# A change to a kernel

A Trainium2 kernel in raw Bass. Each change is traced through the code before it is run; then its result is given, and at the end why.

## The inputs

From the reference program:

~~~python
D_MODEL = 1024
BATCH = 1
SEQ = 256
DEPTH = 2
GRID_W = 64
CTX_LEN = 256
N_EVEN = (DEPTH + 1) // 2
N_ODD = DEPTH // 2
HEAD_DIM = 64
ATTN_HEADS = (D_MODEL // 2) // HEAD_DIM
ATTN_KV_HEADS = ATTN_HEADS // 4
ATTN_GROUP = ATTN_HEADS // ATTN_KV_HEADS
WINDOW = 128
ATTN_BLOCK = 128
ROPE_BASE = 10000.0
HGRN_EXPAND = 128
HGRN_WIDTH = D_MODEL // 2
HGRN_HEADS = HGRN_WIDTH // HGRN_EXPAND
HGRN_DK = HGRN_EXPAND
HGRN_DV = HGRN_EXPAND
CHUNK = 64
RET_HEADS = 4
RET_DK = D_MODEL // RET_HEADS
RET_DV = 2 * RET_DK
RET_BASE = 10000.0
FFN_HIDDEN = -(-8 * D_MODEL // (3 * 256)) * 256
A_Q = ATTN_HEADS * HEAD_DIM
A_KV = ATTN_KV_HEADS * HEAD_DIM
EVEN_PARTS = (('a_q', A_Q), ('a_k', A_KV), ('a_v', A_KV), ('b_q', HGRN_WIDTH), ('b_ff', HGRN_WIDTH),
              ('b_fb', HGRN_WIDTH), ('b_i', HGRN_WIDTH), ('b_g', HGRN_WIDTH))
EVEN_IN = A_Q + 2 * A_KV + 5 * HGRN_WIDTH
EVEN_OUT = A_Q + HGRN_HEADS * HGRN_DV
ODD_OUT = RET_HEADS * RET_DV
EPS = 1e-6
DN_HEADS = 8
def setup_inputs(seed=0):
    out = dict(first_inputs(seed))
    for name, value in second_inputs(seed + 1).items():
        if name != "x":
            out[name + "_2"] = value
    return out
def setup_inputs(seed=0):
    import zlib
    import numpy as np
    out = dict(_drawn_inputs(seed))
    spreads = {}
    factors = {'norm_g': 4.031,
     'attn_qk_norm_g': 8.0,
     'attn_sink': 8.0,
     'hgrn_out_norm_g': 8.0,
     'hgrn_lb': 8.0,
     'norm_mix_2': 4.818,
     'dn_norm_2': 7.643,
     'swa_q_norm_2': 8.0,
     'swa_k_norm_2': 8.0,
     'swa_sinks_2': 3.885,
     'norm_ffn_2': 3.041,
     'ffn_conv_b_2': 5.245}
    for name, (base, spread) in spreads.items():
        noise = np.random.default_rng([zlib.crc32(name.encode()), seed]).standard_normal(out[name].shape)
        drawn = base * np.exp(spread * noise) if base else spread * noise
        out[name] = jnp.asarray(drawn.astype(out[name].dtype))
    for name, factor in factors.items():
        out[name] = (out[name] * factor).astype(out[name].dtype)
    return out
~~~

## The kernel

This version passes the check below. Parts that the changes do not touch are left out, as marked.

~~~python
from contextlib import ExitStack
import numpy as np
import concourse.bass as bass
from concourse import mybir
F32 = mybir.dt.float32
I32 = mybir.dt.int32
U8 = mybir.dt.uint8
ALU = mybir.AluOpType
ACT = mybir.ActivationFunctionType
AXX = mybir.AxisListType.X
P = 128
D = 1024
# ... lines 13 to 82 left out
class Plan:
    def __init__(self):
        self.jobs, self.tiles, self.parts = 0, 0, 0
        self.pairs_used, self.downs = 0, 0
        self.landed, self.released, self.lands = [], [], {}
        self.job, self.tile, self.own = {}, {}, {}
        self.slab_tile = []
        self.who, self.bank, self.before, self.last = "", [], [], {}
        self.pool, self.turn = (0, 1, 2, 3), 0
    def start(self, stage):
        self.job[stage], self.tile[stage], self.own[stage] = self.jobs, self.tiles, []
    def add(self, stage, engine):
        b = self.pool[self.turn % len(self.pool)]
        self.turn += 1
        self.own[stage].append(self.jobs)
        self.who += engine
        self.bank.append(b)
        self.before.append(self.last.get(b))
        self.last[b] = self.jobs
        self.jobs += 1
    def use_banks(self, *pool):
        self.pool, self.turn = pool, 0
    def emptied(self, engine, jobs):
        return self.who[:jobs].count(engine)
    def following(self, engine, n):
        return self.who.find(engine, n)
    def free_jobs(self, stage, n, engine="A"):
        self.start(stage)
        for _ in range(n):
            self.add(stage, engine)
    def weights(self, stage, jobs_per_tile, engine="A"):
        self.start(stage)
        for n in jobs_per_tile:
            for j in range(n):
                self.add(stage, engine[j % len(engine)])
            self.tile_used()
    def ring_used(self, kind, n, halves):
        which = ("tile", self.tiles // 2 % RING) if halves == 2 else ("half", self.tiles % (2 * RING))
        self.lands[which] = self.lands.get(which, 0) + 96
        for _ in range(halves):
            self.landed.append((which, self.lands[which]))
            self.released.append((kind, n))
            self.tiles += 1
    def tile_used(self):
        self.ring_used("job", self.jobs, 2)
    def part_used(self):
        self.parts += 1
        self.ring_used("part", self.parts, 2)
    def sevens(self, up, down):
        self.start(up)
        for _ in range(KF):
            self.pairs_used += 1
            self.ring_used("pair", self.pairs_used, 1)
        self.start(down)
        for p in range(4):
            for c in range(len(CHUNKS)):
                if c < len(CHUNKS) - 1:
                    self.parts += 1
                    self.ring_used("part", self.parts, 1)
                else:
                    self.downs += 7
                    self.ring_used("down", self.downs, 1)
    def slab_tiles(self, stage, n):
        self.start(stage)
        for _ in range(n):
            self.part_used()
    def pairs(self, stage, groups, after=None):
        self.start(stage)
        for p in range(4):
            for g in range(groups):
                if g < groups - 1:
                    self.part_used()
                else:
                    self.add(stage, "V")
                    self.add(stage, "V")
                    self.tile_used()
            if after and p:
                self.free_jobs(f"{after}{p - 1}", 1)
# ... lines 161 to 170 stand in the diff
UNITS, PER_ROUND, SLOTS = 32, 8, 51
CAT_SLOT, PARTS = 35, (36, 37, 38, 40, 42, 45, 48, 49)
def heads_at(slot):
    return [(h, slot - PER_ROUND * (h + 1)) for h in range(HG) if 0 <= slot - PER_ROUND * (h + 1) <= 3 * PER_ROUND]
def units_out(slot):
    lag = 4 if slot < UNITS else 3
    return [o for o in ([slot - 4, slot - 3] if slot == UNITS else [slot - lag]) if 0 <= o < UNITS]
def fill_at(slot):
    return [] if slot >= UNITS else [divmod(3 * (slot % PER_ROUND) + n, KD) for n in range(3)]
def block_order(use):
    return (0, 2, 4, 6, 1, 3, 5, 7) if use % 2 or use == 2 else range(KD)
def mod_conds(g):
    return 2 if g < 4 else 1
def make_plan():
    a = Plan()
    a.slab_tiles("modA", 2)
    a.free_jobs("xT", KD)
    a.slab_tiles("modA2", 2)
    a.free_jobs("norm0", 1)
    def tiles(where, stages, engine="A"):
        job = 0
        for name, jobs in stages:
            a.start(name)
            for n in jobs:
                for left in range(n, 0, -1):
                    a.add(name, engine[(n - left) % len(engine)])
                    if left == 1:
                        a.tile_used()
                    job += 1
    tiles("even", (("even_q", [4]),))
    a.free_jobs("even_k", 4)
    a.free_jobs("even_v", 4)
    tiles("even", (("even_bi", [4]), ("even_bg", [4])))
    a.free_jobs("even_qkT", 2 * NT)
    a.use_banks(0, 1)
    for slot in range(SLOTS):
        for h, t in heads_at(slot):
            if t == 15:
                a.free_jobs(f"hg_o{h}", 1)
        for j, k in fill_at(slot):
            if (j, k) == (0, 0):
                a.start(f"head{slot // PER_ROUND}")
            if k == 0:
                a.add(f"head{slot // PER_ROUND}", "A")
            if (j, k) == (2, KD - 1):
                a.tile_used()
        if slot == CAT_SLOT:
            a.free_jobs("att_catT", KD // 2)
            a.start("even_out_a")
        if slot in PARTS:
            a.add("even_out_a", "V")
            if slot == PARTS[-1]:
                a.tile_used()
    a.use_banks(2, 3, 0, 1)
    a.free_jobs("hg_catT", KD // 2)
    a.weights("even_out", [KD], "V")
    first = a.tile["even_q"]
    a.slab_tile = [first] * 4 + [first + 2] * 6 + [first + 4] * 4 + [first + 8] * 2
    a.free_jobs("norm1", 1)
    a.sevens("ffn0", "down0")
    a.slab_tile += [a.tile["ffn0"] + q - 1 for q in range(KF) for _ in range(up_slabs(q))]
    a.slab_tile += [a.tile["down0"] + n for n in range(4 * len(CHUNKS)) for _ in range(DOWN_SLABS[n])]
    a.free_jobs("norm2", 1)
    a.start("ret_v")
# ... lines 235 to 241 stand in the diff
    a.free_jobs("norm3", 1)
    a.sevens("ffn1", "down1")
    assert len(a.slab_tile) == KD * (len(MOD_GROUPS) - 1)
    for l in range(2):
        a.free_jobs(f"norm@{l}", 1)
        a.weights(f"swa_q@{l}", [2, 2])
        a.free_jobs(f"swa_k@{l}", 2)
        a.free_jobs(f"swa_v@{l}", 2)
        a.weights(f"dn_in@{l}", [4] * 6, "V")
        a.free_jobs(f"swa_qkT@{l}", 6)
        a.start(f"dn_z@{l}")
        a.start(f"dn_cum@{l}")
        a.add(f"dn_z@{l}", "A")
        a.add(f"dn_z@{l}", "A")
        a.add(f"dn_cum@{l}", "V")
        a.tile_used()
        a.add(f"dn_z@{l}", "A")
        a.add(f"dn_z@{l}", "A")
        a.tile_used()
        a.free_jobs(f"swa_oT@{l}", KD)
        a.weights(f"swa_out@{l}", [2, 2])
        a.weights(f"gate_b@{l}", [2, 2])
        a.weights(f"gate_a@{l}", [2, 2])
        a.free_jobs(f"dn_oT@{l}", KD)
        a.weights(f"dn_out@{l}", [2, 2], "V")
        a.free_jobs(f"mergeT@{l}", KD)
        a.weights(f"w_o@{l}", [4, 4], "V")
        a.free_jobs(f"norm_ffn@{l}", 1)
        a.sevens(f"up@{l}", f"down@{l}")
    return a
def need(eng, sem, value):
    if isinstance(value, int) and value <= 0:
        return
    eng.wait_ge(sem, value)
def since(eng, sem, before, n):
    if n > 0:
        eng.wait_ge(sem, before + n)
class Chain:
    def __init__(self, eng, sem):
        self.eng, self.sem, self.n = eng, sem, 0
    def link(self, ins):
        self.n += 1
        ins.then_inc(self.sem, 1)
        self.eng.wait_ge(self.sem, self.n)
class Cursor:
    def __init__(self):
        self.n = 0
    def next(self):
        self.n += 1
        return self.n - 1
def first_then_second_block(nc, a, out):
    pl = make_plan()
    DEPTH2 = a["w_in_2"].shape[0]
    with ExitStack() as ctx:
        def sb(name, shape, dt=F32):
            return ctx.enter_context(nc.sbuf_tensor(name, shape, dt))
        def sem(name):
            return ctx.enter_context(nc.semaphore(name))
        x = sb("x", [P, 2, KD, 256])
        hT = sb("hT", [P, KD, NT * P])
        ring = sb("ring", [P, RING, WT])
        gate = sb("gate", [P, 2, D])
        fconst = sb("fconst", [P, F_WIDTH])
        bconst = sb("bconst", [P, 2048], U8)
        vcols = sb("vcols", [P, 256])
        modc = sb("modc", [P, 4, 2, 48])
        mb = sb("mb", [P, 2, 2, 48])
        ab = sb("ab", [P, 8, 2, KD])
        mod_w = sb("mod_w", [P, 2, 2048])
        mod_rows = sb("mod_rows", [P, 512])
        brow, pcols = sb("brow", [P, 288]), sb("pcols", [P, 216])
        cond = sb("cond", [P, KD, 32])
        st = sb("st", [P, 512])
        erow = sb("erow", [P, 264])
# ... lines 316 to 386 left out
        def rv_sums(pair):
            return [view(8192 + 2048 * pair + 512 * j, 4, P) for j in range(4)]
# ... lines 389 to 417 left out
        dz, sga = view(6144, 2, 1024), x[:, 0, :, :].rearrange("p a b -> p (a b)").rearrange("p (t n) -> p t n", t=2)
        B0 = 8192
        dL, dT, dTT, dQ, dY = ([view(B0 + 1024 * j + 512 * c, 4, 128) for c in range(2)] for j in range(5))
        t_in, t_st = view(B0 + 5120, 4, 128), view(B0 + 5632, 4, 128)
        t_g, kdec, kbe = view(B0 + 6144, 4, 128), view(B0 + 6656, 4, 128), view(B0 + 7168, 4, 128)
        dS, nwT, qdec, o_t = (view(B0 + 7680 + 512 * j, 4, 128) for j in range(4))
        vb = [view(17920, 4, 128), gate[:, 1, 0:512].rearrange("p (h t) -> p h t", h=4)]
        vn = [view(22784 + 512 * c, 4, 128) for c in range(2)]
        l2_sq, l2_rs = view(B0, 2, 512), view(B0 + 1024, 2, 512)
        srope = sb("srope", [P, 2, 16])
        prow = sb("prow", [P, 2, P])
        o_ts = [o_t, gate[:, 0, 0:512].rearrange("p (h e) -> p h e", h=4)]
        dab = st[:, 328:360].rearrange("p (t n) -> p t n", t=2)
        pos_i = sb("pos_i", [P, 2], I32)
        ident_in, masks_in = sem("ident_in"), sem("masks_in")
        const_in, rows_in, x_in, even_in = sem("const_in"), sem("rows_in"), sem("x_in"), sem("even_in")
        lrow_in, lbc_in, pos_in = sem("layer_rows_in"), sem("layer_bcast_in"), sem("positions_in")
        dtab_in = [sem("dtab0_in"), sem("dtab1_in")]
        mod_in = [sem("mod0_in"), sem("mod1_in")]
        mod_used, mod_red, mod_sb, mod_t, mod_c = sem("mod_slabs_used"), sem("mod_summed"), sem("mod_rows_sb"), sem("mod_cols_ps"), sem("mod_cols_sb")
        out_stored = sem("out_stored")
        w_in = [sem(f"weights{s}_in") for s in range(RING)]
        h_in = [sem(f"half_weights{s}_in") for s in range(2 * RING)]
        w_part = sem("weights_partly_used")
        small_in, even_kv_in = sem("small_weights_in"), sem("even_key_value_weights_in")
        st_ws, st_ts = sem("st_weight_sums"), sem("st_input_sums")
        st_p1, st_p6, st_p7, st_p2, st_x, st_z = (sem(f"st_{n}") for n in (
            "product1", "product6", "product7", "product2", "x_full", "z_full"))
        st_p1s, st_u2s, st_u3s, st_g0, st_g1 = (sem(f"st_{n}") for n in ("p1_copied", "u2_copied", "u3_copied", "gate0", "gate1"))
        st_c00, st_c11, st_c10, st_ff = (sem(f"st_{n}") for n in ("gate0_sum", "up1_sum", "up0_sum", "block_done"))
        st_d, st_dt, st_e = sem("st_down_product"), sem("st_down_copied"), sem("st_down_emptied")
        par_ps, par_sb = sem("params_ps"), sem("params_sb")
        rv_s, rv_t = sem("rv_input_sums"), sem("rv_weight_sums")
        rv_p1, rv_p6, rv_p7, rv_p2, rv_x, rv_z = (sem(f"rv_{n}") for n in (
            "product1", "product6", "product7", "product2", "x_full", "z_full"))
        rv_p1s, rv_u2s, rv_u3s = sem("rv_p1_copied"), sem("rv_u2_copied"), sem("rv_u3_copied")
        rv_c00, rv_c01, rv_c11, rv_c10 = (sem(f"rv_{n}") for n in ("c00", "c01", "c11", "c10"))
        st_tap, st_cv = sem("st_conv_started"), sem("st_conv_done")
        out_ps, out_sb = sem("out_ps"), sem("out_sb")
        acc_full, acc_a, acc_v = sem("acc_full"), sem("acc_emptied_by_scalar"), sem("acc_emptied_by_vector")
        vcol_ps, vcol_sb, cond_e, cond_ready = sem("vcol_ps"), sem("vcol_sb"), sem("cond_e"), sem("cond_ready")
        dve_chain, act_chain = sem("dve_chain"), sem("act_chain")
        setup_done = sem("setup_done")
        ang_ready, rope_ready = sem("ang_ready"), sem("rope_ready")
        norm_sq, norm_add, norm_rs = sem("norm_squares"), sem("norm_added"), sem("norm_rs")
        norm_h, h_ready = sem("norm_scaled"), sem("h_ready")
        merged = sem("merged")
        qk_ss, qk_rs, qk_ready = sem("qk_ss"), sem("qk_rs"), sem("qk_ready")
        att_s, att_m, att_p, att_t, att_pt, att_o, att_d = (sem(f"att_{n}") for n in (
            "scores", "shifted", "probs", "transposed", "pt_copied", "out_ps", "out_done"))
        lb_x, lb_e = sem("lb_x"), sem("lb_e")
        hg_in, hg_f, hg_lf, hg_cum, hg_e, hg_prod = (sem(f"hg_{n}") for n in ("in", "f", "logf", "cum", "exps", "products"))
        hg_kt, hg_kts, hg_s, hg_ss, hg_u, hg_st = (sem(f"hg_{n}") for n in (
            "kd_ps", "kd_sb", "scores_ps", "scores_sb", "updates", "states"))
        hg_osq, hg_ors, cat_ready = sem("hg_out_ss"), sem("hg_out_rs"), sem("cat_ready")
        ff_silu = sem("ff_silu")
        ret_rope, ret_s, ret_p, ret_o, ret_rs, ret_n = (sem(f"ret_{n}") for n in (
            "roped", "scores", "weighted", "out_ps", "rstd", "normed"))
        lcol_ps, lcol_sb = sem("layer_cols_ps"), sem("layer_cols_sb")
        dc_silu = sem("dn_silu")
        l2_sqd, l2_ps, l2_rsd, l2_done = sem("l2_sq"), sem("l2_ps"), sem("l2_rs"), sem("l2_done")
        gb_x, gb_e, gc_in, gc_sb, gc_e = (sem(f"dn_{n}") for n in (
            "gate_x", "gate_e", "g", "cum_sb", "cum_e"))
        tg_in, tg_ps, dec_in, dec_e = sem("dn_tri_g"), sem("dn_cum_rows"), sem("dn_decay_in"), sem("dn_decay")
        kq_ps, l_ready, kv_ps, kv_sb = sem("dn_kk_qk"), sem("dn_triangle"), sem("dn_kv_ps"), sem("dn_kv_sb")
        inv_y, inv_ys, inv_t, inv_d = (sem(f"inv_{n}") for n in ("y_ps", "y_sb", "t_ps", "t_sb"))
        dz_ready, mix_ready = sem("dn_z_ready"), sem("mix_gates_ready")
        fin_n = sem("dn_fin_read")
        fin_ps, fin_sb, dn_rs, dn_o = sem("dn_fin_ps"), sem("dn_fin_sb"), sem("dn_out_rs"), sem("dn_out_done")
        def wcols(w, lo, hi):
            return w.rearrange("(k p) n -> p k n", p=P)[:, :, lo:hi]
        block = ctx.enter_context(nc.Block())
        @block.sync
        def _(sp):
# ... lines 492 to 498 stand in the diff
                    if i in first_tile and t < first_tile[i]:
                        return
                    if i >= 2 and pl.slab_tile[i - 2] > t - 2 * RING:
                        return
                    if i >= 2:
                        sp.wait_ge(mod_used, i - 1)
                    layer, g = MOD_GROUPS[1 + i // KD]
                    w = a["mod_w"][layer] if layer < 2 else a["w_ada_2"][layer - 2]
                    k = i % KD
                    sp.dma_start(mod_w[:, i % 2, :], w[P * k:P * (k + 1), 2048 * g:2048 * g + 2048]).then_inc(
                        mod_in[i % 2], 16)
                    slab.next()
            def load(*parts, halves=2):
                t = tile.n
                tile.n += halves
                load_slabs(t)
                for n in range(max(0, t - 2 * RING), max(0, t - 2 * RING + halves)):
                    kind, count = pl.released[n]
                    sp.wait_ge(released[kind], count)
                width = at = sum(q.shape[2] for q in parts)
                first = 2048 * (t % 2)
                for p in reversed(parts):
                    k, n = p.shape[1], p.shape[2]
                    at -= n
                    dst = ring[:, t // 2 % RING, first:first + k * width].rearrange("p (k n) -> p k n", k=k)[:, :, at:at + n]
                    signal = w_in[t // 2 % RING] if halves == 2 else h_in[t % (2 * RING)]
                    sp.dma_start(dst, p).then_inc(signal, 96 // len(parts))
            for t in range(4):
                load(wcols(a["mod_w"][0], 0, 2048)[:, 2 * t:2 * t + 2, :])
            ew = a["even_w_in"][0]
            load(wcols(ew, 0, 512))
            sp.dma_start(ekv_w, wcols(ew, 512, 768)).then_inc(even_kv_in, 16)
            for lo in (2304, 2816):
                load(wcols(ew, lo, lo + 512))
            for h in range(HG):
                load(*(wcols(ew, lo + P * h, lo + P * h + P) for lo in (1280, 1792, 768)))
            for h in range(2):
                load(wcols(a["even_w_out"][0][512 * h:512 * h + 512, :], 0, D))
            def up_pairs(w):
                for b in range(KF):
                    load(wcols(w, P * b, P * b + P), wcols(w, FF + P * b, FF + P * b + P), halves=1)
            def down_chunks(w):
                for p in range(4):
                    at = 0
                    for n in CHUNKS:
                        load(wcols(w[P * at:P * (at + n), :], 256 * p, 256 * p + 256), halves=1)
                        at += n
            def down(w_down, groups):
                for p in range(4):
                    at = 0
                    for n in groups:
                        load(wcols(w_down[P * at:P * (at + n), :], 256 * p, 256 * p + 256))
                        at += n
            def layer_rows(l):
                for dst, src in (
                    (prow[0:96, 0, :], a["dn_conv_2"][l].rearrange("k (b p) -> (k b) p", p=P)),
                    (prow[96:104, 0, :], a["norm_mix_2"][l:l + 1].rearrange("o (b p) -> (o b) p", p=P)),
                    (prow[104:112, 0, :], a["norm_ffn_2"][l:l + 1].rearrange("o (b p) -> (o b) p", p=P)),
                    (prow[0:66, 1, :], a["ffn_conv_2"][l].rearrange("k (b p) -> (k b) p", p=P)),
                    (prow[66:88, 1, :], a["ffn_conv_b_2"][l:l + 1].rearrange("o (b p) -> (o b) p", p=P)),
                ):
                    sp.dma_start(dst, src).then_inc(lrow_in, 16)
                at = 0
                for name in ("dn_dt_bias_2", "dn_a_log_2", "swa_q_norm_2", "swa_k_norm_2", "swa_sinks_2", "dn_norm_2"):
                    n = a[name].shape[1]
                    sp.dma_start(brow[:, at:at + n], a[name][l:l + 1].to_broadcast([P, n])).then_inc(lbc_in, 16)
                    at += n
            up_pairs(a["ffn_w_in"][0])
            down_chunks(a["ffn_w_out"][0])
            for c in (4, 5, 6, 7, 0, 1, 2, 3, 8, 9, 10, 11):
                load(wcols(a["odd_w_in"][0], 512 * c, 512 * c + 512))
            down(a["odd_w_out"][0], (16,))
            def small_weights(l):
                if l:
                    sp.wait_ge(acc_full, pl.own[f"swa_v@{l - 1}"][-1] + 1)
# ... lines 574 to 599 left out
            assert tile.n == pl.tiles and slab.n == len(pl.slab_tile)
# ... lines 601 to 606 left out
        def _(pe):
            job, tile, summed, own, filling = Cursor(), Cursor(), Cursor(), Cursor(), Cursor()
# ... lines 609 to 635 left out
            def bank():
                n = job.next()
# ... lines 638 to 642 left out
            def stage(name):
                assert (job.n, tile.n) == (pl.job[name_of(name)], pl.tile[name_of(name)]), name
# ... lines 645 to 649 left out
            def by_token(tiles, width, src=hT, where=None, w=None):
                w = weights(width) if w is None else w
                for i in tiles:
# ... lines 653 to 657 left out
                    ins.then_inc(acc_full, 1)
                    mod_after(where)
            def by_feature(blocks, lo, hi, where=None):
                w = weights(P * blocks)
                for f in range(blocks):
# ... lines 663 to 667 left out
                    ins.then_inc(acc_full, 1)
                    mod_after(where)
            def fill(n, src, tiles):
                for _ in range(n):
# ... lines 672 to 679 left out
                    if k == KD - 1:
                        ins.then_inc(acc_full, 1)
            def down(src, groups, width, ready, after=lambda p: None):
                for p in range(4):
                    banks = [bank() for _ in range(PAIR)]
                    at = 0
                    for g, n in enumerate(groups):
                        w = weights(256, n)
                        for f, b in enumerate(banks):
# ... lines 689 to 693 left out
                            if g == len(groups) - 1:
                                ins.then_inc(acc_full, 1)
                        if g < len(groups) - 1:
                            ins.then_inc(w_part, 1)
                        at += n
                    after(p)
            def transposed(src, tiles, blocks=1, first=0, last=KD):
                for k in range(first * blocks, last * blocks, blocks):
# ... lines 702 to 706 left out
                    ins.then_inc(acc_full, 1)
# ... lines 708 to 712 left out
            def mod_tiles(name, first):
                stage(name)
                for k in (first, first + 2):
                    w = weights(2048, 2)
                    mod_slab(w[:, 0, :], k)
                    mod_slab(w[:, 1, :], k + 1).then_inc(w_part, 1)
# ... lines 719 to 738 left out
            def mod_after(where):
                if where:
                    job_ = own.next()
                    if job_ - 1 in MOD_SUM_AFTER.get(where, ()):
                        mod_turn()
                    if job_ in MOD_SUM_AFTER.get(where, ()):
# ... lines 745 to 748 left out
            def norm(use, width, name):
# ... lines 750 to 754 left out
                nc.tensor.matmul(b[:, 0:width], ones, n_sq[1][:, 0:width], start=False, stop=True).then_inc(acc_full, 1)
# ... lines 756 to 796 left out
            by_token(BOTH, 512, where="even")
            pe.wait_ge(even_kv_in, 16)
            for v in range(2):
                by_token(BOTH, P, where="even", w=ekv_w[:, :, P * v:P * (v + 1)])
            for _ in range(2):
                by_token(BOTH, 512, where="even")
            stage("even_qkT")
            for i in BOTH:
# ... lines 805 to 808 left out
                ins.then_inc(acc_full, 1)
                b = bank()
                nc.tensor.transpose(b[:, 0:P], qk_p[i][:, 512:640], ident).then_inc(acc_full, 1)
# ... lines 812 to 848 left out
            def outputs(h):
                assert job.n == pl.job[f"hg_o{h}"]
# ... lines 851 to 863 left out
                ins.then_inc(acc_full, 1)
# ... lines 865 to 878 left out
            def out_block(w, f, first):
# ... lines 880 to 882 left out
                ins.then_inc(acc_full, 1)
            for slot in range(SLOTS):
# ... lines 885 to 891 left out
                for j, kk in fill_at(slot):
# ... lines 893 to 898 left out
                    if kk == KD - 1:
                        ins.then_inc(acc_full, 1)
# ... lines 901 to 926 left out
                if slot == PARTS[0]:
                    done("att_catT", KD // 2)
                    part = out_half("even_out_a", 0)
                if slot in PARTS:
                    next(part)
# ... lines 932 to 951 left out
            def seven_products(f, use, width, up_name, down_name, ffT, mods=False, params=None, final=False):
# ... lines 953 to 955 left out
                emptied(job.n)
# ... lines 957 to 996 left out
                def product3(q):
# ... lines 998 to 1000 left out
                    product(z_(q), A[q][1][1], T4, False, True, more=True).then_inc(st_z, 1)
# ... lines 1002 to 1024 left out
                for n in range(4 * len(CHUNKS)):
# ... lines 1026 to 1047 left out
                    if last:
                        ins.then_inc(st_d, 1)
# ... lines 1050 to 1057 left out
                    if last:
                        ins.then_inc(st_d, 1)
# ... lines 1060 to 1068 left out
                    if last:
                        ins.then_inc(st_d, 1)
# ... lines 1071 to 1078 left out
                    if last:
                        ins.then_inc(st_d, 1)
# ... lines 1081 to 1088 left out
                    if last:
                        ins.then_inc(st_d, 1)
# ... lines 1091 to 1096 left out
                    if last:
                        ins.then_inc(st_d, 1)
# ... lines 1099 to 1105 left out
                    product(where[3], a_[1][1], t4, first, last).then_inc(st_d if last else w_part, 1)
# ... lines 1107 to 1114 left out
            def retention_values(use):
                stage("ret_v")
                emptied(job.n)
                fresh[0] = None
                h = by_parity(hT)
                A = [[[h[:, :, e, 256 * pair + P * i:256 * pair + P * (i + 1)] for e in range(2)] for i in range(2)]
                     for pair in range(2)]
# ... lines 1122 to 1157 left out
                def product4(q):
# ... lines 1159 to 1161 left out
                    product(x_(q), rv_sums(q % 2)[3], B[q // 2][1][1], False, True, more=True).then_inc(rv_x, 1)
                def product3(q):
                    pe.wait_ge(rv_t, 4 * (q // 2) + 4)
                    pe.wait_ge(rv_c11, q + 1)
                    product(z_(q), A[q % 2][1][1], rv_weight_sums(q // 2)[2], False, True, more=True).then_inc(rv_z, 1)
# ... lines 1167 to 1172 left out
                for q in range(1, units):
# ... lines 1174 to 1180 left out
                    mod_after("odd")
# ... lines 1182 to 1184 left out
                mod_after("odd")
# ... lines 1186 to 1195 left out
            for lo in (256, 256, 0, 0):
                by_feature(4, lo, 512, where="odd")
            for _ in range(4):
                by_token(LAT, 512, where="odd")
# ... lines 1200 to 1228 left out
            down(roT, (16,), 256, lambda b: None)
            norm(3, 256, "norm3")
            seven_products(1, 3, 256, "ffn1", "down1", ffT2, params=0)
            for l in range(DEPTH2):
# ... lines 1233 to 1243 left out
                for i in range(2):
                    pe.wait_ge(qk_ready, l * 2 + (NT + i + 1))
                    for j2 in range(2):
# ... lines 1247 to 1250 left out
                        ins.then_inc(acc_full, 1)
                    b = bank()
                    nc.tensor.transpose(b[:, 0:P], s_p[:, i, 1024:1152], ident).then_inc(acc_full, 1)
# ... lines 1254 to 1264 left out
                def between(u):
                    if u == 15:
# ... lines 1267 to 1270 left out
                        nc.tensor.matmul(cum[:, 16:24], ones, dg_[:, 0, :], start=True, stop=True).then_inc(acc_full, 1)
# ... lines 1272 to 1385 left out
                seven_products(2 + l, 5 + 2 * l, 256, "up", "down", ffT2, params=l + 1 if l + 1 < DEPTH2 else None,
                               final=l + 1 == DEPTH2)
            assert job.n == pl.jobs and tile.n == pl.tiles
        @block.scalar
        def _(act):
            job, summed, own = Cursor(), Cursor(), Cursor()
# ... lines 1392 to 1413 left out
            def evac(dst, width, func=ACT.Copy, rows_=P, shape=None, first=0, signal=True, **kw):
                if first == 0:
                    job.now = pl.following("A", job.n)
                    job.n = job.now + 1
                    act.wait_ge(acc_full, job.now + 1)
                src = acc[0:rows_, pl.bank[job.now], first:first + width]
# ... lines 1420 to 1426 left out
            def stage(name):
                assert pl.following("A", job.n) == pl.following("A", pl.job[name_of(name)]), name
# ... lines 1429 to 1432 left out
            def mod_turn():
                g = turned[0]
                layer, part = MOD_GROUPS[g]
                act.wait_ge(mod_t, g + 1)
                cols = mx[:, 2 + (g >= 3), :].rearrange("p (q c r) -> p c q r", q=4, c=4)
                for j in range(2 if g < 4 else 1):
                    ins = nc.scalar.activation(
                        modc[:, layer, j, 16 * part:16 * part + 16].rearrange("p (c q) -> p c q", c=4),
# ... lines 1441 to 1447 left out
            def mod_after(where):
                job_ = own.next()
                if job_ - 1 in MOD_SUM_AFTER.get(where, ()):
                    mod_turn()
                if job_ in MOD_SUM_AFTER.get(where, ()):
# ... lines 1453 to 1473 left out
            def inverse_rms(width):
                evac(n_sq[0][:, 0:width], width, ACT.Ln, bias=eps[:, 0:1], scale=1.0 / D)
                act.wait_ge(acc_a, pl.emptied("A", job.now + 1))
# ... lines 1477 to 1519 left out
            act.wait_ge(w_part, 4)
# ... lines 1521 to 1527 left out
            for i in BOTH:
                evac(qk_raw[:, i, 0:512], 512)
                mod_after("even")
            for i in BOTH:
                evac(qk_raw[:, i, 512:640], P)
                mod_after("even")
            for i in BOTH:
                evac(v_raw[:, i, :], P)
                mod_after("even")
# ... lines 1537 to 1543 left out
            for i in BOTH:
                evac(hv[:, i, :], 512)
                mod_after("even")
            for i in BOTH:
                evac(hg_[:, i, :], 512, ACT.Silu)
                mod_after("even")
# ... lines 1550 to 1708 left out
            def down_done(f, width, block):
                p, e = block // 2, 28 * f + 7 * (block // 2)
                if block % 2 == 0:
                    act.wait_ge(st_d, 28 * f + 7 * p + 1)
# ... lines 1713 to 1744 left out
            for q in range(9):
# ... lines 1746 to 1751 left out
                if q >= 1:
                    act.wait_ge(rv_x, q)
# ... lines 1754 to 1759 left out
                if q >= 1:
                    mod_after("odd")
# ... lines 1762 to 1766 left out
            for f in range(8):
                evac(rq[:, f, :], 256)
                mod_after("odd")
            for f in range(8):
                evac(rk[:, f, :], 512)
                mod_after("odd")
            for c in range(4):
                for t in range(2):
                    evac(rg[:, t, 512 * c:512 * (c + 1)], 512, ACT.Silu)
                    mod_after("odd")
# ... lines 1777 to 1805 left out
            for l in range(DEPTH2):
# ... lines 1807 to 1914 left out
                act.wait_ge(acc_a, pl.emptied("A", pl.job[name_of("dn_oT")]))
# ... lines 1916 to 1939 left out
        def _(dve):
# ... lines 1941 to 1948 left out
            def filled(name, n):
                job = pl.own[name_of(name)][n - 1]
                dve.wait_ge(acc_full, job + 1)
                return acc[:, pl.bank[job], :]
# ... lines 1953 to 2080 left out
            for part in parts:
                link(V.scalar_tensor_tensor(a_sin, t3, -part, a_sin, ALU.mult, ALU.add))
# ... lines 2083 to 2181 left out
            def masked_scores(h, d):
                if h:
                    dve.wait_ge(acc_full, pl.job[f"hg_o{h - 1}"] + 1)
# ... lines 2185 to 2268 left out
            def weights_summed(n, tile, pairs):
                s2, s3, s4 = weight_sums(n, pairs)
                f, m = divmod(n, KF + 12)
                if m >= 2:
                    kind, count = ("down" if pl.released[tile - 2][0] == "down" else "part", pl.released[tile - 2][1])
                    if m < KF + 2:
                        dve.wait_ge(st_x, KF * f + m - 1)
                    else:
                        dve.wait_ge(st_d if kind == "down" else w_part, count)
# ... lines 2278 to 2284 left out
            dve.wait_ge(acc_full, pl.own["hg_catT"][-1] + 1)
# ... lines 2286 to 2299 left out
            def seven_products(f, use, width, up_name, down_name, ffT, conds, params=None, mods=False, conv=None):
# ... lines 2301 to 2311 left out
                for q in range(KF + 2):
# ... lines 2313 to 2323 left out
                    if q >= 2:
                        o = q - 2
                        dve.wait_ge(st_z, pair0 + o + 1)
# ... lines 2327 to 2387 left out
                for n in range(12):
# ... lines 2389 to 2401 left out
                    if c < 2:
                        continue
                    d, e = down0 + 7 * p, emp0 + 7 * p
                    xq, mq = {}, {}
                    for i in range(2):
                        for t in range(2):
                            xq[i, t] = x[:, t, 2 * p + i, :] if width == 512 else x[:, 1, 2 * p + i, P * t:P * (t + 1)]
                            mq[i, t] = m[:, (1 - t) if width == 512 else 0, first + 2 * p + i:first + 2 * p + i + 1]
                    def gated(i, t, y):
                        return V.scalar_tensor_tensor(xq[i, t], y, mq[i, t], xq[i, t], ALU.mult, ALU.add)
                    dve.wait_ge(st_d, d + 2)
                    gated(0, 0, where[2]).then_inc(st_e, 1)
                    dve.wait_ge(st_d, d + 3)
                    gated(0, 1, where[4]).then_inc(st_e, 1)
                    dve.wait_ge(st_dt, 4 * f + p + 1)
                    dve.wait_ge(st_e, e + 1)
                    gated(0, 0, t1)
                    dve.wait_ge(st_d, d + 4)
                    gated(1, 1, where[5])
                    dve.wait_ge(st_d, d + 5)
                    V.tensor_tensor(u2, where[6], t1, ALU.add).then_inc(st_e, 1)
                    dve.wait_ge(st_e, e + 3)
                    dve.wait_ge(st_d, d + 6)
                    V.tensor_tensor(u3, where[7], u2, ALU.add).then_inc(st_e, 1)
                    dve.wait_ge(st_e, e + 4)
                    gated(0, 1, u3).then_inc(st_e, 1)
                    gated(1, 1, u3)
                    gated(1, 0, where[5]).then_inc(st_e, 1)
                    dve.wait_ge(st_e, e + 6)
                    link(gated(1, 0, u2))
                    dve.wait_ge(st_d, d + 7)
                    gated(1, 0, where[3]).then_inc(st_e, 1)
                    for block in (2 * p, 2 * p + 1):
                        if use < 7 and 0 < block < KD - 1:
                            add_square(use + 1, block, width)
            seven_products(0, 1, 512, "ffn0", "down0", ffT4, (1, 0), mods=True)
            def value_weights_summed(c, only=(0, 1)):
                t3, t2, t4 = rv_weight_sums(c)
                t = pl.tile["ret_v"] + 2 * c
                b = rv_tile(t)
                if 0 in only:
                    need(dve, rv_z, 2 * c - 2)
                    dve.wait_ge(w_in[t // 2 % RING], pl.landed[t][1])
                    V.tensor_tensor(t3, b[0][0], b[0][1], ALU.subtract).then_inc(rv_t, 1)
                    V.tensor_tensor(b[0][1], b[0][1], b[1][1], ALU.add).then_inc(rv_t, 1)
                if 1 in only:
                    dve.wait_ge(rv_t, 4 * c + 2)
                    V.tensor_tensor(t2, b[0][1], b[0][0], ALU.subtract).then_inc(rv_t, 1)
                    dve.wait_ge(rv_t, 4 * c + 3)
                    V.tensor_tensor(t4, b[1][0], t2, ALU.subtract).then_inc(rv_t, 1)
            def value_inputs_summed(pair):
                s1, s3, s2, s4 = rv_sums(pair)
                h = by_parity(hT)
                (a00, a01), (a10, a11) = ([h[:, :, e, 256 * pair + P * i:256 * pair + P * (i + 1)] for e in range(2)]
                                          for i in range(2))
                V.tensor_tensor(s1, a10, a00, ALU.subtract).then_inc(rv_s, 1)
                V.tensor_tensor(s3, a11, a10, ALU.subtract).then_inc(rv_s, 1)
                dve.wait_ge(rv_s, 4 * pair + 1)
                V.tensor_tensor(s2, a11, s1, ALU.subtract).then_inc(rv_s, 1)
                dve.wait_ge(rv_s, 4 * pair + 3)
                V.tensor_tensor(s4, a01, s2, ALU.subtract).then_inc(rv_s, 1)
            value_weights_summed(0, (0,))
            scaled_x(2, 512)
            dve.wait_ge(h_ready, KD * 3)
            value_inputs_summed(0)
            value_weights_summed(0, (1,))
            value_inputs_summed(1)
            p1, u2, u3 = (rv_copies[:, j] for j in range(3))
            for q in range(10):
                if 1 <= q < 9:
                    o = q - 1
                    dve.wait_ge(rv_u3s, o + 1)
                    V.tensor_tensor(rv_out(o, 1, 1), seven(2 + o % 3, 256), u3[:, o % 2], ALU.add).then_inc(rv_c11, 1)
                if q >= 2:
# ... lines 2476 to 2487 stand in the diff
            rt_c, rt_s = r_t[:, 0], r_t[:, 1]
            for h in range(RET):
                mod_slabs(MOD_ODD[h])
                for last, v in enumerate((rq[:, 2 * h:2 * h + 2, :], rk[:, 2 * h:2 * h + 2, 256:512])):
                    job_done("ret_k", 2 * h + 2)
                    V.tensor_tensor(rt_c, v, cos, ALU.mult)
                    link(V.tensor_tensor(rt_s, v, sin, ALU.mult))
                    V.tensor_tensor(v[:, 0, :], rt_c[:, 0, :], rt_s[:, 1, :], ALU.subtract)
                    ins = V.tensor_tensor(v[:, 1, :], rt_c[:, 1, :], rt_s[:, 0, :], ALU.add)
                    if not last:
                        link(ins)
                ins.then_inc(ret_rope, 1)
                dve.wait_ge(ret_rope, h + 1)
            def weighted(h):
                dve.wait_ge(dtab_in[h % 2], 16 * (h // 2 + 1))
                if h >= 2:
                    dve.wait_ge(ret_o, 2 * (h - 1))
                for s2 in range(2):
                    dve.wait_ge(ret_s, 2 * h + s2 + 1)
                    V.tensor_tensor(r_P[:, h % 2, 2 * s2:2 * s2 + 2, :], mx[:, s2, :].rearrange("p (s t) -> p s t", s=2),
                                    r_D[:, h % 2, 2 * s2:2 * s2 + 2, :], ALU.mult).then_inc(ret_p, 1)
            job_done("ret_g", 8)
            weighted(0)
            for h in range(RET):
                if h + 1 < RET:
                    weighted(h + 1)
                for t in range(2):
                    n = 2 * h + t
                    dve.wait_ge(ret_rs, n + 1)
                    g = rg[:, t, 512 * h:512 * (h + 1)]
                    V.scalar_tensor_tensor(g, mx[:, 2 + t, :], st[:, 408 + n:409 + n], g,
                                           ALU.mult, ALU.mult).then_inc(ret_n, 1)
            residual("ret_out", (0,), 3, 256, early=lambda: weights_summed(KF + 12, pl.tile["ffn1"], 4))
            dve.wait_ge(mod_c, 12)
            def layer_params(l):
                dve.wait_ge(par_sb, 2 * l + 2)
                link(V.tensor_tensor(mb[:, l, 0, :], modc[:, 2 + l, 0, :], vcols[:, 48 * l + 128:48 * l + 176], ALU.add))
                for j in range(2):
                    at = 8 + 24 * j
                    link(V.scalar_tensor_tensor(ab[:, 4 + 2 * l + j, 0, :], mb[:, l, 0, at:at + KD], 1.0,
                                                pcols[:, 96 + KD * j:104 + KD * j], ALU.add, ALU.mult))
            seven_products(1, 3, 256, "ffn1", "down1", ffT2, (0,), params=0)
            for l in range(DEPTH2):
                layer[0] = l
                scaled_x(4 + 2 * l, 256)
                dve.wait_ge(lbc_in, l * 96 + 96)
                for i in range(2):
                    job_done("swa_k", i + 1)
                    link(V.tensor_tensor(s_t1, sqk[:, i, :], sqk[:, i, :], ALU.mult))
                    ins = V.tensor_reduce(st[:, 80 + 18 * i:98 + 18 * i], s_t1.rearrange("p (h d) -> p h d", h=18),
                                          axis=AXX, op=ALU.add)
                    if i == 0:
                        link(ins)
                    else:
                        ins.then_inc(qk_ss, 1)
                def query_keys(i):
                    dve.wait_ge(rope_ready, 1)
                    dve.wait_ge(qk_rs, l + 2)
                    raw = sqk[:, i, :].rearrange("p (h d) -> p h d", h=18)
                    link(V.tensor_tensor(raw, raw, rep(st[:, 120 + 18 * i:138 + 18 * i], 2, [P, 18, HD]), ALU.mult))
                    V.tensor_tensor(raw[:, 0:16, :], raw[:, 0:16, :], rep(brow[:, 16:80], 1, [P, 16, HD]), ALU.mult)
                    link(V.tensor_tensor(raw[:, 16:18, :], raw[:, 16:18, :], rep(brow[:, 80:144], 1, [P, 2, HD]), ALU.mult))
                    r1 = raw[:, :, 0:16].rearrange("p h (g f) -> p h g f", g=2)
                    c1 = s_t0[:, 0:288].rearrange("p (h g f) -> p h g f", h=18, g=2)
                    c2 = s_t1[:, 0:288].rearrange("p (h g f) -> p h g f", h=18, g=2)
                    for g in range(2):
                        V.tensor_tensor(c1[:, :, g, :], r1[:, :, g, :], rep(srope[:, i, 0:8], 1, [P, 18, 8]), ALU.mult)
                        ins = V.tensor_tensor(c2[:, :, g, :], r1[:, :, g, :], rep(srope[:, i, 8:16], 1, [P, 18, 8]), ALU.mult)
                    link(ins)
                    V.tensor_tensor(r1[:, :, 0, :], c1[:, :, 0, :], c2[:, :, 1, :], ALU.subtract)
                    link(V.tensor_tensor(r1[:, :, 1, :], c1[:, :, 1, :], c2[:, :, 0, :], ALU.add))
                    sp_ = s_p[:, i, 0:1024].rearrange("p (j v d) -> p v j d", j=8, v=2)
                    for v in range(2):
                        V.tensor_copy(sp_[:, v], raw[:, 8 * v:8 * v + 8, :])
# ... lines 2562 to 2699 left out
                seven_products(2 + l, 5 + 2 * l, 256, f"up@{l}", f"down@{l}", ffT2, (0,),
# ... lines 2701 to 2718 left out
~~~

## The check

Each version is built for the chip and then run in the instruction-level simulator with its race detector on. The run must end, and the outputs must be finite and agree with the reference within bounds. A version can fail by a data race, a semaphore race, a deadlock, NaN or inf, wrong values, a read of memory that it has not written, or a refusal by the build. The simulator fills memory that was never written with NaN and refuses most reads of bytes that still belong to an earlier tile.

## Change 1, to the kernel above

~~~diff
--- before.py
+++ after.py
@@ -161,10 +161,10 @@
         if after:
             self.free_jobs(f"{after}3", 1)
 MOD_GROUPS = [(layer, g) for layer in range(4) for g in range(3)]
-MOD_SUM_AFTER = {"even": (13,), "odd": (2, 6, 18, 30)}
+MOD_SUM_AFTER = {"even": (13,), "odd": (4, 8, 19, 30)}
 MOD_EARLY = 8
 MOD_UP_SUM, MOD_DOWN_SUM = {9: 3, 19: 4}, {3: 5, 7: 6, 11: 7}
-MOD_UNITS, MOD_ODD = (2, 2, 2, 2, 2, 2, 2, 2), (6, 2, 2, 2)
+MOD_UNITS, MOD_ODD = (0, 2, 2, 2, 2, 2, 2, 2), (8, 2, 2, 2)
 def up_slabs(q):
     return 1 if q not in (0, 9) and q < KF else 0
 DOWN_SLABS = (2, 2, 2, 2, 2, 2, 2, 2, 3, 3, 2, 0)
@@ -235,7 +235,7 @@
     for c in range(4):
         a.ring_used("unit", 2 * c + 2, 2)
     tiles("odd", (("ret_q", [4, 4]), ("ret_k", [4, 4]), ("ret_g", [2] * 4)))
-    a.slab_tile += [a.tile["ret_v"] + n for n in (0, 0, 2, 2, 2, 2, 4, 4, 4, 4, 6, 6, 6, 6, 8, 8, 8, 8, 10, 10, 10, 10,
+    a.slab_tile += [a.tile["ret_v"] + n for n in (2, 2, 2, 2, 4, 4, 4, 4, 6, 6, 6, 6, 8, 8, 8, 8, 8, 10, 10, 10, 10, 10,
                                                   12, 12, 14, 14, 16, 16)]
     a.free_jobs("ret_oT", KD)
     a.pairs("ret_out", 1)
@@ -492,7 +492,7 @@
             tile, slab = Cursor(), Cursor()
             first_tile = {0: pl.tile["even_bi"], 1: pl.tile["even_bi"], KD * 2: pl.tile["ffn0"] + 3,
                           KD * 2 + 1: pl.tile["ffn0"] + 3}
-            released = {"job": acc_full, "part": w_part, "pair": st_z, "down": st_d, "unit": rv_z}
+            released = {"job": acc_full, "part": w_part, "pair": st_z, "down": st_d, "unit": rv_x}
             def load_slabs(t):
                 while slab.n < len(pl.slab_tile):
                     i = slab.n
@@ -2476,12 +2476,12 @@
                     o = q - 2
                     dve.wait_ge(rv_z, o + 1)
                     V.tensor_tensor(rv_out(o, 1, 0), seven(2 + o % 3, 256), u2[:, o % 2], ALU.add).then_inc(rv_c10, 1)
+                if q % 2 == 1 and q < 7:
+                    value_weights_summed(q // 2 + 1)
                 if q < 8:
                     dve.wait_ge(rv_p2, q + 1)
                     dve.wait_ge(rv_p1s, q + 1)
                     V.tensor_tensor(rv_out(q, 0, 0), seven(5, 256), p1[:, q % 2], ALU.add).then_inc(rv_c00, 1)
-                    if q % 2 == 0 and q < 6:
-                        value_weights_summed(q // 2 + 1)
                     mod_slabs(MOD_UNITS[q])
             rr = const("ret_rope")
             cos, sin = rep(rr[:, 0:256], 1, [P, 2, 256]), rep(rr[:, 256:512], 1, [P, 2, 256])
~~~

### Trace

1. Hunks in order.
 - `MOD_SUM_AFTER["odd"]`: (2,6,18,30) becomes (4,8,19,30), moving modulation sums and turns on PE and ScalarE.
 - `MOD_UNITS` and `MOD_ODD`: VectorE takes 0 slabs in unit 0 and 8 before head 0.
 - `slab_tile`: new tile numbers for the 28 odd slabs.
 - `released["unit"]`: `rv_z` becomes `rv_x`, gating reloads of the ret_v ring tiles.
 - `value_weights_summed(q // 2 + 1)`: moved from q=0,2,4 after c00 to q=1,3,5 before c00; touches the ring, the sums and `rv_t`.

2. Slab totals. New list: four 2s, four 4s, four 6s, five 8s, five 10s, then six more, 28 in all. Consumption is 14+14=28; the old was 16+12=28. The assertion `len(a.slab_tile) == KD * (len(MOD_GROUPS) - 1)` still sees 88.

3. Are groups complete before their sums? Before the odd part 16+20+24=60 slabs are used (KF=22), so groups close at odd slab 4, 12, 20, 28. New running totals: q=1:2, q=2:4, q=6:12, q=7:14, head 0:22, head 3:28. The first closes at VectorE q=2 and is summed at own job 4, in PE turn q=5. The second closes at q=6 and is summed at own job 8, the first ret_q job. The third closes before head 0's rope and is summed at job 19, in ret_k. The last keeps job 30. Each group is closed by VectorE work that does not need the PE job carrying its sum.

4. Does the next group overwrite an unsummed one, or wait in a circle? Group two starts at VectorE q=3 while the first sum is in PE turn 5. Formerly the start was q=2 and the sum turn 3, so the distance grows by one. A single accumulator would block VectorE at q=3, before c00(4) that a later unit needs. The accumulator and its waits are in left-out lines. Printed numbers show a similar distance: group 7 closes inside down n=9, whose three slabs also start group 8, with its sum at n=11. That is suggestive only; it stays an unseen risk.

5. Do PE and ScalarE agree on jobs? PE calls `mod_after("odd")` seven times for q=1..7 and once after; ScalarE calls it for q=1..8. Both count 8, so job 8 is the first ret_q job on both, and the turn at job 9 matches.

6. Slab loading. Slabs 2 to 5 become eligible at t=ret_v+2+2*RING. Slab 2 waits for slab 0's use (q=1); slab 4 for slab 2's use (q=2). The preceding release is `rv_x >= 2`, unit 1's fourth product, which needs none of these slabs. Slab 11 becomes eligible at ret_v+6+2*RING, after `rv_x >= 6`. Slab 22 waits for slab 20, used before head 0, whose weight tiles are earlier than that load. No cycle in the printed lines.

7. Does `rv_x` free a ring tile too early? Product 4 reads `B[q // 2][1][1]`, ring bytes; product 3 reads `rv_weight_sums(q // 2)[2]`, t4, which is a separate sum. So the later `rv_z` guards no ring read of product 3. Count 2c+2 is product 4 of the second unit on that tile. The Trainium skill's TensorE page says matmuls start and complete in program order, so earlier products of that unit are covered; where product 2 is issued is left out.

8. VectorE also reads the tile for t4. c00 reads the single `seven(5, 256)`, so unit 2c+1 must follow c00(2c), which VectorE issues after `value_weights_summed(c)` at q=2c-1. That reader precedes the release.

9. Is the move too late? c=1 at q=1 waits for unit 0's `rv_u3s`; c=2 at q=3 for unit 2's u3 and `rv_z >= 2`; c=3 at q=5 for unit 4's u3 and `rv_z >= 4`. Those need weights c-1 only, provided PE turn q uses unit q. `need(dve, rv_z, 2 * c - 2)` asks 0, 2, 4, already met by the waits just above it. `rv_t` still rises in order 4, 8, 12, 16.

10. Weighing. The riskiest access is the loader overwriting a ret_v tile after `rv_x`; product 3's operand being t4 closes it. The hidden accumulator spacing of step 4 is the remaining doubt. The counts were all adjusted consistently, so the forecast is a pass.

Verdict before the run: it passes the check (chance of passing: 71 in 100).

### Result

The version passed the check. It also gave the right result on a Trainium2 chip.

## Why change 1 passed

A near version deadlocked:

~~~text
DeadlockException: Deadlock detected!
simulate(): machine quiescent with 15 timeline(s) still parked — deadlock:
  Core 0: PE is stuck at I-3969 (EventSemaphore, just before kernel.py:1207): mod_cols_sb (Sem117) is 11 and must be >= 12. Everything found on this core that adds to it has run; ACT I-11965 (Activation, kernel.py:1439) is the last in program order.
  Core 0: PL is stuck at I-21171 (EventSemaphore): barrier_Pool_Activation_PE_DVE_SP_gather (Sem96) is 0 and must be >= 4.
~~~

From that version to this one:

~~~diff
--- before.py
+++ after.py
@@ -162,5 +162,5 @@
             self.free_jobs(f"{after}3", 1)
 MOD_GROUPS = [(layer, g) for layer in range(4) for g in range(3)]
-MOD_SUM_AFTER = {"even": (13,), "odd": (4, 8, 20, 32)}
+MOD_SUM_AFTER = {"even": (13,), "odd": (4, 8, 19, 30)}
 MOD_EARLY = 8
 MOD_UP_SUM, MOD_DOWN_SUM = {9: 3, 19: 4}, {3: 5, 7: 6, 11: 7}
~~~

The place most easily broken is the schedule of modulation turns. Both PE and ScalarE call `mod_after("odd")` a fixed number of times: 8 in the ret_v units, 8 for ret_q, 8 for ret_k and 8 for ret_g. `Cursor.next()` returns `self.n - 1`, so with the cursor starting at zero (its reset is not printed) `job_` runs 0 to 31. A sum fires when `job_` is in the tuple, and its turn one job later, at `job_ - 1`. The tuple `"odd": (4, 8, 19, 30)` therefore takes its last sum at 30 and its last turn at 31, the final call.

The near version's tuple ended in 32. No call has that index, so neither the fourth odd sum nor its turn is issued. `MOD_GROUPS` has 12 groups; the message shows `mod_cols_sb` at 11 where PE needs 12, with ScalarE's last increment already run. The move from 20 to 19 likely plays no part: 20 and 21 both lie within range.

VectorE's slabs keep pace. The groups close at odd slabs 4, 12, 20 and 28, reached at q=2, q=6, head 0 and head 3, before the work of jobs 4, 8, 19 and 30 needs them without a cycle in the printed waits. The deciding rule is in the code; the message confirms the missing count.

The trace in hindsight. Step 3 decided it: it matched each group's closing slab to its sum job and found no circle. It did not test the end of the range. "The last keeps job 30" is true, but the trace never counted the 32 calls or noted that the turn needs job 31, which is the limit the near version crossed.



Step 4 rested on left-out accumulator waits, step 7 on where product 2 is issued, step 9 on PE turn q using unit q, and step 5 on the unprinted value of `units`. The pass settles that the accumulator spacing doubted in step 4 neither deadlocks nor gives wrong values in this run.

To carry over. When work is hung on numbered calls, such as a sum at `job_` and its turn one call later, count all the calls from zero and check that both the last index and the one after it exist on every engine that follows the table.
